# Issue order of small vector loads, adaptive-modulation loads and partial sums around the first projection of a two-layer attention, convolution and FFN trunk

A Trainium2 kernel in Tile, reviewed for correctness before it was run.

## The reference

~~~python
import math
import jax, jax.numpy as jnp
from jax import lax
import numpy as np
D_MODEL = 1024
BATCH = 1
SEQ = 256
DEPTH = 2
N_HEADS = 8
HEAD_DIM = 64
ATTN_WIDTH = N_HEADS * HEAD_DIM
ROT_DIM = HEAD_DIM // 4
ROPE_THETA = 500000.0
MOBA_BLOCK = 256
MOBA_TOPK = 3
Q_CHUNK = 32
CONV_WIDTH = D_MODEL // 2
CONV_KERNEL = 31
D_FF = 4 * D_MODEL
IN_COLS = 3 * ATTN_WIDTH + 2 * CONV_WIDTH + 2 * D_MODEL
DN_ALPHA = (2 * DEPTH) ** 0.25
DN_BETA = (8 * DEPTH) ** -0.25
ADA_SCALE = 0.1
LN_EPS = 1e-5
NEG_INF = -1e30
kernel_name = "hybrid_moba_conformer_gated_deepnorm"
def layer_norm(x, g, b):
    xf = x.astype(jnp.float32)
    mu = jnp.mean(xf, -1, keepdims=True)
    var = jnp.mean(jnp.square(xf - mu), -1, keepdims=True)
    return ((xf - mu) * lax.rsqrt(var + LN_EPS)).astype(x.dtype) * g + b
def partial_rope(x, cos, sin):
    half = ROT_DIM // 2
    x1, x2, rest = x[..., :half], x[..., half:ROT_DIM], x[..., ROT_DIM:]
    return jnp.concatenate([x1 * cos - x2 * sin, x2 * cos + x1 * sin, rest], -1)
def moba_attention(q, k, v):
    B, H, S, hd = q.shape
    n_blk = -(-S // MOBA_BLOCK)
    pad = n_blk * MOBA_BLOCK - S
    kp = jnp.pad(k, ((0, 0), (0, 0), (0, pad), (0, 0)))
    vp = jnp.pad(v, ((0, 0), (0, 0), (0, pad), (0, 0)))
    kb = kp.reshape(B, H, n_blk, MOBA_BLOCK, hd)
    vb = vp.reshape(B, H, n_blk, MOBA_BLOCK, hd)
    k_mean = jnp.mean(kb.astype(jnp.float32), axis=3).astype(q.dtype)
    topk = min(MOBA_TOPK, n_blk)
    scale = hd ** -0.5
    n_chunks = S // Q_CHUNK
    q_chunks = jnp.moveaxis(q.reshape(B, H, n_chunks, Q_CHUNK, hd), 2, 0)
    b_idx = jnp.arange(B)[:, None, None, None]
    h_idx = jnp.arange(H)[None, :, None, None]
    blk_ids = jnp.arange(n_blk)
    def attend_chunk(args):
        ci, qc = args
        q_pos = ci * Q_CHUNK + jnp.arange(Q_CHUNK)
        own = (ci * Q_CHUNK) // MOBA_BLOCK
        gate = jnp.einsum('bhqd,bhnd->bhqn', qc, k_mean, preferred_element_type=jnp.float32)
        gate = jnp.where(blk_ids < own, gate, NEG_INF)
        _, sel = lax.top_k(gate, topk)
        sel_ok = jnp.arange(topk) < own
        k_sel = kb[b_idx, h_idx, sel]
        v_sel = vb[b_idx, h_idx, sel]
        s_sel = jnp.einsum('bhqd,bhqjtd->bhqjt', qc, k_sel, preferred_element_type=jnp.float32) * scale
        s_sel = jnp.where(sel_ok[:, None], s_sel, NEG_INF)
        k_own = lax.dynamic_slice_in_dim(kp, own * MOBA_BLOCK, MOBA_BLOCK, axis=2)
        v_own = lax.dynamic_slice_in_dim(vp, own * MOBA_BLOCK, MOBA_BLOCK, axis=2)
        s_own = jnp.einsum('bhqd,bhtd->bhqt', qc, k_own, preferred_element_type=jnp.float32) * scale
        k_pos = own * MOBA_BLOCK + jnp.arange(MOBA_BLOCK)
        s_own = jnp.where(k_pos[None, :] <= q_pos[:, None], s_own, NEG_INF)
        logits = jnp.concatenate([s_sel.reshape(B, H, Q_CHUNK, topk * MOBA_BLOCK), s_own], -1)
        p = jax.nn.softmax(logits, axis=-1).astype(v.dtype)
        p_sel = p[..., :topk * MOBA_BLOCK].reshape(B, H, Q_CHUNK, topk, MOBA_BLOCK)
        p_own = p[..., topk * MOBA_BLOCK:]
        return (jnp.einsum('bhqjt,bhqjtd->bhqd', p_sel, v_sel)
                + jnp.einsum('bhqt,bhtd->bhqd', p_own, v_own))
    out = lax.map(attend_chunk, (jnp.arange(n_chunks), q_chunks))
    return jnp.moveaxis(out, 0, 2).reshape(B, H, S, hd)
def conformer_conv(glu_in, dw_w, dw_b, ln_g, ln_b, w_pw):
    a, g = jnp.split(glu_in, 2, axis=-1)
    h = a * jax.nn.sigmoid(g)
    h = lax.conv_general_dilated(h, dw_w[:, None, :], window_strides=(1,),
                                 padding=[(CONV_KERNEL - 1, 0)],
                                 dimension_numbers=('NWC', 'WIO', 'NWC'),
                                 feature_group_count=CONV_WIDTH) + dw_b
    h = jax.nn.silu(layer_norm(h, ln_g, ln_b))
    return h @ w_pw
def mixer(u, cos, sin, w_in, w_attn_br, dw_w, dw_b, cln_g, cln_b, w_conv_pw, w_out):
    B, S, _ = u.shape
    proj = u @ w_in
    splits = [ATTN_WIDTH, 2 * ATTN_WIDTH, 3 * ATTN_WIDTH,
              3 * ATTN_WIDTH + 2 * CONV_WIDTH, 3 * ATTN_WIDTH + 2 * CONV_WIDTH + D_MODEL]
    q, k, v, glu_in, g_attn, g_conv = jnp.split(proj, splits, axis=-1)
    q = partial_rope(q.reshape(B, S, N_HEADS, HEAD_DIM), cos, sin).transpose(0, 2, 1, 3)
    k = partial_rope(k.reshape(B, S, N_HEADS, HEAD_DIM), cos, sin).transpose(0, 2, 1, 3)
    v = v.reshape(B, S, N_HEADS, HEAD_DIM).transpose(0, 2, 1, 3)
    attn = moba_attention(q, k, v).transpose(0, 2, 1, 3).reshape(B, S, ATTN_WIDTH)
    y_attn = attn @ w_attn_br
    y_conv = conformer_conv(glu_in, dw_w, dw_b, cln_g, cln_b, w_conv_pw)
    merged = jax.nn.sigmoid(g_attn) * y_attn + jax.nn.sigmoid(g_conv) * y_conv
    return merged @ w_out
def setup_inputs(seed: int = 0) -> dict:
    key = jax.random.key(seed)
    ks = jax.random.split(key, 20)
    f32 = jnp.float32
    L, D, A, C = DEPTH, D_MODEL, ATTN_WIDTH, CONV_WIDTH
    nrm = lambda k, shape, s: jax.random.normal(k, shape, f32) * s
    return {
        "x": jax.random.normal(ks[0], (BATCH, SEQ, D), f32),
        "c": jax.random.normal(ks[1], (BATCH, D), f32),
        "positions": jnp.broadcast_to(jnp.arange(SEQ, dtype=jnp.int32), (BATCH, SEQ)),
        "w_in": nrm(ks[2], (L, D, IN_COLS), D ** -0.5),
        "w_attn_br": nrm(ks[3], (L, A, D), A ** -0.5),
        "conv_dw_w": nrm(ks[4], (L, CONV_KERNEL, C), CONV_KERNEL ** -0.5),
        "conv_dw_b": nrm(ks[5], (L, C), 0.02),
        "conv_ln_g": 1.0 + nrm(ks[6], (L, C), 0.02),
        "conv_ln_b": nrm(ks[7], (L, C), 0.02),
        "w_conv_pw": nrm(ks[8], (L, C, D), C ** -0.5),
        "w_out": nrm(ks[9], (L, D, D), DN_BETA * D ** -0.5),
        "w_ada": nrm(ks[10], (L, D, 6 * D), ADA_SCALE * D ** -0.5),
        "b_ada": nrm(ks[11], (L, 6 * D), 0.02),
        "ln_mix_g": 1.0 + nrm(ks[12], (L, D), 0.02),
        "ln_mix_b": nrm(ks[13], (L, D), 0.02),
        "w_up": nrm(ks[14], (L, D, D_FF), D ** -0.5),
        "w_down": nrm(ks[15], (L, D_FF, D), DN_BETA * D_FF ** -0.5),
        "ln_ffn_g": 1.0 + nrm(ks[16], (L, D), 0.02),
        "ln_ffn_b": nrm(ks[17], (L, D), 0.02),
    }
def reference(x, c, positions, w_in, w_attn_br, conv_dw_w, conv_dw_b, conv_ln_g, conv_ln_b,
              w_conv_pw, w_out, w_ada, b_ada, ln_mix_g, ln_mix_b, w_up, w_down,
              ln_ffn_g, ln_ffn_b):
    inv_freq = ROPE_THETA ** (-jnp.arange(0, ROT_DIM, 2, dtype=jnp.float32) / ROT_DIM)
    ang = positions.astype(jnp.float32)[..., None] * inv_freq
    cos = jnp.cos(ang)[:, :, None, :].astype(x.dtype)
    sin = jnp.sin(ang)[:, :, None, :].astype(x.dtype)
    c_act = jax.nn.silu(c)
    for l in range(DEPTH):
        ada = c_act @ w_ada[l] + b_ada[l]
        sh1, sc1, gt1, sh2, sc2, gt2 = [t[:, None, :] for t in jnp.split(ada, 6, axis=-1)]
        u = x * (1.0 + sc1) + sh1
        y = mixer(u, cos, sin, w_in[l], w_attn_br[l], conv_dw_w[l], conv_dw_b[l],
                  conv_ln_g[l], conv_ln_b[l], w_conv_pw[l], w_out[l])
        x = layer_norm(DN_ALPHA * x + (1.0 + gt1) * y, ln_mix_g[l], ln_mix_b[l])
        u = x * (1.0 + sc2) + sh2
        h = jnp.square(jax.nn.relu(u @ w_up[l])) @ w_down[l]
        x = layer_norm(DN_ALPHA * x + (1.0 + gt2) * h, ln_ffn_g[l], ln_ffn_b[l])
    return x
_drawn_inputs = setup_inputs
def setup_inputs(seed=0):
    import zlib
    import numpy as np
    out = dict(_drawn_inputs(seed))
    spreads = {}
    factors = {'conv_dw_b': 7.338, 'conv_ln_g': 8.0, 'conv_ln_b': 8.0}
    for name, (base, spread) in spreads.items():
        noise = np.random.default_rng([zlib.crc32(name.encode()), seed]).standard_normal(out[name].shape)
        drawn = base * np.exp(spread * noise) if base else spread * noise
        out[name] = __import__('jax').numpy.asarray(drawn.astype(out[name].dtype))
    for name, factor in factors.items():
        out[name] = (out[name] * factor).astype(out[name].dtype)
    return out
~~~

## The kernel before

This version passed the check below.

Parts that the change does not touch are left out, as marked.

~~~python
import math
from contextlib import ExitStack
import numpy as _np0
import concourse.bass as bass
import concourse.tile as tile
from concourse import mybir
from concourse._compat import with_exitstack
from concourse.masks import make_identity
F32 = mybir.dt.float32
F32R = mybir.dt.float32r
BF16 = mybir.dt.bfloat16
I32 = mybir.dt.int32
AF = mybir.ActivationFunctionType
ALU = mybir.AluOpType
AX = mybir.AxisListType
PSUM = bass.MemoryType.PSUM
D = 1024
KT = 8
S = 256
L = 2
ATT = 512
NH = 8
HD = 64
ROT = 16
THETA = 500000.0
CW = 512
CK = 31
DFF = 4096
ALPHA = (2 * L) ** 0.25
EPS = 1e-5
RING = 8
RAW = 5
ADA_MIX = 2.0
ADA_BUFS = 3
CONV_GAP = (0.35, 0.35)
WARM = (12, 6, 10)
ACT_TAPS = (30, 15)
NORM_PRIO = 300
FFN_WAIT = 16
ATTN_GAP = (3.0, 1.6)
ATTN_WAIT = (0.0, 1.0)
CONV_LAG = (1.0, 3.0)
ROPE_GAP = (0.8, 0.3)
ROPE_PRIO = 300
ADA_GAP = 0.8
ATTN_AT = ((0, 1, 2, 3), (0, 1, 2, 3))
MIX_AT = (11, 9)
FFN_AT = (11, 10)
HTR_AT = ((4, 6), (4, 6))
GATE_LAG = 0.5
MAX_PRIO = 100
EXP_PRIO = 100
LATE = (0, 3)
ADA_PRIO = 0
PT_PRIO = 100
CL_PRIO = 100
ADA_LAG = 1.0
ADA_FFN = 1.2
H = [slice(0, 128), slice(128, 256)]
class Background:
# ... lines 61 to 63 left out
    def add(self, gen, after=0.0):
        self.gens.append([gen, self.now + after])
    def step(self):
        self.now += 1.0
        for e in list(self.gens):
            while e[1] <= self.now:
                try:
                    e[1] += next(e[0])
                except StopIteration:
                    self.gens.remove(e)
                    break
    def finish(self, gen, until=None):
        for e in list(self.gens):
            if e[0] is gen and until is None:
                self.gens.remove(e)
        while until is None or not until():
            if next(gen, self) is self:
                break
class Stream:
    def __init__(self, nc, raw, split, units, order):
        self.nc, self.raw, self.split, self.units, self.order = nc, raw, split, units, order
        self.behind = ()
        self.splits = []
        self.live = {}
        self.made = 0
        self.taken = 0
    def make(self):
        nc = self.nc
        src = self.units[self.made]
        w = self.raw.tile([128, 1024], F32, name=f"w{self.made}", tag="raw")
        v = w if len(src.shape) == 2 else w.rearrange("p (k n) -> p k n", k=src.shape[1])
        nc.sync.dma_start(v, src)
        wh = self.split.tile([128, 1024], F32R, name=f"wh{self.made}", tag="wh")
        wl = self.split.tile([128, 1024], F32R, name=f"wl{self.made}", tag="wl")
        a = nc.scalar.activation(wh, w, AF.Copy)
        b = nc.vector.tensor_tensor(wl, w, wh.bitcast(F32), op=ALU.subtract)
        for i, j in zip((a, b), self.behind):
            self.order(i, j)
        self.behind = ()
        self.splits.append(b)
        self.live[self.made] = (wh, wl)
        self.made += 1
    def fill(self):
        while len(self.live) < RING and self.made < len(self.units):
            self.make()
    def made_last(self, n):
        return self.splits[len(self.splits) - n:]
    def window(self, n):
        while self.made < self.taken + n:
            self.make()
        ids = list(range(self.taken, self.taken + n))
        self.taken += n
        assert all(i in self.live for i in ids)
        return ids
    def done(self, i):
        del self.live[i]
        self.fill()
@with_exitstack
def trunk_kernel(ctx: ExitStack, tc: tile.TileContext, x_in, c_in, positions, w_in, w_attn_br,
                 conv_dw_w, conv_dw_b, conv_ln_g, conv_ln_b, w_conv_pw, w_out, w_ada, b_ada,
                 ln_mix_g, ln_mix_b, w_up, w_down, ln_ffn_g, ln_ffn_b, out):
    nc = tc.nc
    pool = lambda name, bufs, **kw: ctx.enter_context(tc.tile_pool(name=name, bufs=bufs, **kw))
# ... lines 127 to 140 left out
    def bank(name, p=mm):
        return p.tile([128, 512], F32, name=name, tag="bank")
    ident = const.tile([128, 128], F32, name="ident")
    make_identity(nc, ident)
    identb = const.tile([128, 128], BF16, name="identb")
    nc.vector.tensor_copy(identb, ident)
    maskb = const.tile([128, 128], BF16, name="maskb")
# ... lines 148 to 150 left out
    selb = const.tile([128, 128], F32R, name="selb")
    ones = const.tile([128, 128], F32R, name="ones")
    one32 = const.tile([128, 32], F32, name="one32")
    nc.gpsimd.memset(one32, 0.0)
    nc.gpsimd.memset(one32[:, 0:1], 1.0)
    mhalf = const.tile([128, 1], F32, name="mhalf")
    nc.gpsimd.memset(mhalf, -0.5)
    hconv = const.tile([128, 4, CK - 1 + S], F32, name="hconv")
    nc.gpsimd.memset(hconv[:, :, 0:CK - 1], 0.0)
    crow = t_p.tile([KT, 128], F32, name="crow", tag="t")
    nc.sync.dma_start(crow, c_in.rearrange("o (j p) -> (o j) p", p=128))
    xall = const.tile([128, 2, D], F32, name="xall")
    xt = [xall[:, h, :] for h in range(2)]
    def load_x(i):
        nc.sync.dma_start(xall[:, :, 256 * i:256 * i + 256],
                          x_in[0, :, 256 * i:256 * i + 256].rearrange("(h p) n -> p h n", p=128))
    def load_ada0(k0, nk, p, tag):
        src = w_ada[0, :, 0:2 * D].rearrange("(j p) (v n) -> p j v n", p=128, v=2)
        blocks = []
        for j in range(0, KT, 4 // nk):
            t = p.tile([128, 4 // nk, 2, 128 * nk], F32, name=f"ada0_{k0}{j}", tag=tag)
            for v in range(2):
                nc.sync.dma_start(t[:, :, v, :], src[:, j:j + 4 // nk, v, 128 * k0:128 * (k0 + nk)])
            blocks += [t[:, i] for i in range(4 // nk)]
        return blocks
    load_x(0)
    ada0 = load_ada0(0, 1, g_p, "g")
    brow = t_p.tile([48, 128], F32, name="brow", tag="t")
    nc.scalar.dma_start(brow, b_ada[0:1, :].rearrange("o (j p) -> (o j) p", p=128))
    rows, taps = [], []
    posi = const.tile([128, 2], I32, name="posi")
    def vector_loads(l, engine):
        r = t_p.tile([92, 128], F32, name=f"rows{l}", tag="t")
        rows.append(r)
        t = t_p.tile([4 * CK, 128], F32, name=f"taps{l}", tag="t")
        taps.append(t)
        o = 0
        for v, n in ((b_ada, 48), (ln_mix_g, 8), (ln_mix_b, 8), (ln_ffn_g, 8), (ln_ffn_b, 8),
                     (conv_ln_g, 4), (conv_ln_b, 4), (conv_dw_b, 4)):
            engine.dma_start(r[o:o + n, :], v[l:l + 1, :].rearrange("o (j p) -> (o j) p", p=128))
            o += n
            yield
        engine.dma_start(t, conv_dw_w[l].rearrange("j (q p) -> (j q) p", p=128))
        yield
        if l == 0:
            for h in range(2):
                engine.dma_start(posi[:, h:h + 1], positions[0:1, H[h]].rearrange("o p -> p o"))
                yield
    def load_vectors(l):
        for _ in vector_loads(l, nc.sync):
            pass
    cpad = const.tile([128, KT, 32], F32, name="cpad")
    nc.vector.memset(cpad, 0.0)
    cb = bank("cb", tr)
    nc.tensor.transpose(cb[:, 0:KT], crow, ident[:KT, :KT])
    chalf = const.tile([128, KT], F32, name="chalf")
    nc.scalar.activation(chalf, cb[:, 0:KT], AF.Copy, scale=0.5)
    cth = const.tile([128, KT], F32, name="cth")
    made_c = nc.scalar.activation(cth, chalf, AF.Tanh)
    ccol = const.tile([128, KT], F32, name="ccol")
    nc.vector.scalar_tensor_tensor(ccol, cth, 1.0, chalf, op0=ALU.add, op1=ALU.mult)
    nc.vector.tensor_copy(cpad[:, :, 0:1].rearrange("p k o -> p (k o)"), ccol)
    b0 = bank("b0", tr)
    nc.tensor.transpose(b0[:, 0:16], brow[0:16, :], ident[:16, :16])
    bcol = const.tile([128, 16], F32, name="bcol")
# ... lines 216 to 218 left out
    def row_units(w, k0, n, c0):
        for k in range(k0, k0 + n):
            units.append(w[k * 128:(k + 1) * 128, c0:c0 + 1024])
    def pair_units(w, kts, c0):
        for k in range(0, kts, 2):
            units.append(w[k * 128:(k + 2) * 128, c0:c0 + 512].rearrange("(k p) n -> p k n", p=128))
    for l in range(L):
        if l == 0:
            for k in range(0, 8, 2):
                row_units(w_in[l], k, 1, 1536)
                units.append(w_in[l, k * 128:(k + 2) * 128, 0:512].rearrange("(k p) n -> p k n", p=128))
                row_units(w_in[l], k + 1, 1, 1536)
            row_units(w_in[l], 0, 8, 512)
# ... lines 232 to 248 left out
    def order(later, earlier):
        tc.add_manual_dep(later.ins, earlier.ins.name,
                          mybir.DependencyInfo(mybir.DependencyClass.NoSync, mybir.DependencyReason.DATA), reason="order")
    ws = Stream(nc, raw_p, split_p, units, order)
    def rowmm(b, lh, ll, wh, wl, first, last):
        nc.tensor.matmul(b, lh, wh, start=first, stop=False, skip_group_check=True)
        nc.tensor.matmul(b, lh, wl, start=False, stop=False, skip_group_check=True)
        return nc.tensor.matmul(b, ll, wh, start=False, stop=last, skip_group_check=True)
    def colmm(b, wh, wl, rh, rl, first, last):
        nc.tensor.matmul(b, wh, rh, start=first, stop=False, skip_group_check=True)
        nc.tensor.matmul(b, wh, rl, start=False, stop=False, skip_group_check=True)
        nc.tensor.matmul(b, wl, rh, start=False, stop=last, skip_group_check=True)
    def place(instrs, n):
        places.append([n, instrs])
    def placed(m):
        for p in list(places):
            p[0] -= 1
            if p[0] <= 0:
                for t in p[1]:
                    order(t, m)
                places.remove(p)
    def row_phase(ids, h, lhs, banks, first=True, last=True, release=False):
# ... lines 271 to 280 left out
    def col_group(ids, rhs, banks):
        for n, i in enumerate(ids):
# ... lines 283 to 290 left out
                        o = o.rearrange("p (h t) -> p h t", h=2)
                    colmm(o, wh[:, fs], wl[:, fs], rh, rl, first and f % 2 == 0, last)
            ws.done(i)
            bg.step()
    def transpose4(src, name, made=None):
        b = bank(name, tr)
        for i in range(4):
            t = nc.tensor.transpose(b[:, 128 * i:128 * i + 128], src[:, 128 * i:128 * i + 128], ident)
            if made is not None:
                made.append(t)
        return b
    adac = [const.tile([128, 48], F32, name=f"adac{l}") for l in range(L)]
    def ada_load(l, v, c, q):
        n0 = v * D + 512 * c
        t = ada_p.tile([128, 2, 512], F32, name=f"ada{l}{v}{c}{q}", tag="ada")
        return t, nc.sync.dma_start(t, w_ada[l, q * 256:(q + 1) * 256, n0:n0 + 512].rearrange("(j p) n -> p j n", p=128))
    def ada_part(b, srcs, first, last, loads=()):
        for j, src in enumerate(srcs):
            m = nc.tensor.matmul(b[32 * j:32 * j + 32, :], cpad[:, (0 if first else 4) + j, :], src,
                       start=first, stop=last, tile_position=(0, 32 * j))
            for d in loads:
                tc.add_manual_dep(m.ins, d.ins.name,
                                  mybir.DependencyInfo(mybir.DependencyClass.Sync, mybir.DependencyReason.DATA), reason="together")
    def ada_copy(b, name):
        e = t_p.tile([128, b.shape[1]], F32, name=f"adae{name}", tag="t")
        with tc.high_priority(ADA_PRIO):
            return e, nc.scalar.activation(e, b, AF.Copy)
    def ada_pe_chunk(l, v, c):
        tiles = []
        for q in range(4):
            tiles.append(ada_load(l, v, c, q))
            yield ADA_GAP
            if q == 1:
                b = bank(f"adab{l}{v}{c}", tr)
            if q % 2:
                ada_part(b, [tiles[q - 1 + j // 2][0][:, j % 2] for j in range(4)], q == 1, q == 3,
                         loads=[t[1] for t in tiles[q - 1:]])
        e, _ = ada_copy(b, f"{l}{v}{c}")
        yield ADA_LAG
        return e
    def ada_pe_cols(l, v):
        for c in range(2):
            e = yield from ada_pe_chunk(l, v, c)
            b = transpose4(e, f"adat{l}{v}{c}").rearrange("p (f r) -> p f r", r=128)
            o = adac[l][:, v * 8 + 4 * c:v * 8 + 4 * c + 4]
            with tc.high_priority(ADA_PRIO):
                nc.vector.tensor_reduce(o, b[:, :, 0:128:32], axis=AX.X, op=ALU.add)
            nc.vector.tensor_tensor(o, o, cols[l]["b_ada"][:, v * 8 + 4 * c:v * 8 + 4 * c + 4], op=ALU.add)
            yield 0.0
    def gate_tile(l, v, hold):
        t = gt_p.tile([128, D], F32, name=f"gt{l}{v}", tag="gt")
        nc.sync.dma_start(t, b_ada[l:l + 1, v * D:(v + 1) * D].partition_broadcast(128))
        hold[l, v] = t
        return t
    def gate_rows(t, c, sel, e):
        hi = t_p.tile([128, 512], F32R, name="gh", tag="t")
        lo = t_p.tile([128, 512], F32R, name="gl", tag="t")
        with tc.high_priority(ADA_PRIO):
            nc.scalar.activation(hi, e, AF.Copy)
            nc.vector.tensor_tensor(lo, e, hi.bitcast(F32), op=ALU.subtract)
        yield GATE_LAG
        b = bank("gtb", tr)
        nc.tensor.matmul(b, sel, hi, start=True, stop=False)
# ... lines 354 to 357 left out
    def ada_pe_gate(l, v, hold):
        t = gate_tile(l, v, hold)
        for c in range(2):
            e = yield from ada_pe_chunk(l, v, c)
            yield from gate_rows(t, c, selb, e)
            yield 0.0
    def ada_dve_cols(l, v):
        acc = [c_p.tile([128, D], F32, name=f"adaa{l}{v}{i}", tag="c") for i in range(2)]
        for j in range(8):
            for i in range(2):
                src = ada_p.tile([128, D], F32, name=f"ada{l}{v}{j}{i}", tag="ada")
                nc.sync.dma_start(src, w_ada[l, 128 * j:128 * j + 128, (v + i) * D:(v + i + 1) * D])
                if j == 0:
                    order(nc.vector.tensor_scalar(acc[i], src, ccol[:, 0:1], None, op0=ALU.mult), made_u[0])
                else:
                    nc.vector.scalar_tensor_tensor(acc[i], src, ccol[:, j:j + 1], acc[i], op0=ALU.mult, op1=ALU.add)
                yield ADA_FFN
        yield ADA_LAG
        b = bank(f"adar{l}{v}", tr)
        for i in range(4):
            nc.tensor.matmul(b[32 * i:32 * i + 32, :], one32, acc[i // 2][:, 512 * (i % 2):512 * (i % 2) + 512],
                             start=True, stop=True, tile_position=(0, 32 * i))
        e = t_p.tile([128, 512], F32, name=f"adae{l}{v}", tag="t")
        nc.scalar.activation(e, b, AF.Copy)
        yield ADA_LAG
        b = transpose4(e, f"adat{l}{v}").rearrange("p (f r) -> p f r", r=128)[:, :, 0:128:32].rearrange("p f r -> p r f")
        o = adac[l][:, v * 8:v * 8 + 16].rearrange("p (r f) -> p r f", f=4)
        nc.vector.tensor_tensor(o, b, cols[l]["b_ada"][:, v * 8:v * 8 + 16].rearrange("p (r f) -> p r f", f=4), op=ALU.add)
        ready.add((l, v))
        yield 0.0
    def ada_dve_gate(l, v, hold, before=None, gap=None):
        acc = c_p.tile([128, D], F32, name=f"adaa{l}{v}", tag="c")
        for j in range(8):
            src = ada_p.tile([128, D], F32, name=f"ada{l}{v}{j}", tag="ada")
            nc.sync.dma_start(src, w_ada[l, 128 * j:128 * j + 128, v * D:(v + 1) * D])
            if j == 0:
                i = nc.vector.tensor_scalar(acc, src, ccol[:, 0:1], None, op0=ALU.mult)
                if made_u[0] is not None:
                    order(i, made_u[0])
            else:
                nc.vector.scalar_tensor_tensor(acc, src, ccol[:, j:j + 1], acc, op0=ALU.mult, op1=ALU.add)
            yield gap or ADA_FFN
        while before in hold:
            yield 1.0
        t = gate_tile(l, v, hold)
        yield ADA_LAG
        for c in range(2):
            yield from gate_rows(t, c, ones, acc[:, 512 * c:512 * c + 512])
            yield 0.0
    gts, made_u, ready = {}, [None], set()
    places = []
    def chain(*gens):
        for g in gens:
            yield from g
    def u_tiles():
        return (u_p.tile([128, 2, KT, 128], F32R, name="uh", tag="uh"), u_p.tile([128, 2, KT, 128], F32R, name="ul", tag="ul"))
    def make_u(u, h, G, B, at):
        uh, ul = u
        for c in range(2):
# ... lines 417 to 419 left out
            f = t_p.tile([128, 4, 128], F32, name="uf", tag="t")
# ... lines 421 to 426 left out
    def rstd_of(var, name):
        ve = s_p.tile([128, 1], F32, name="ve", tag="ve")
        nc.vector.tensor_scalar(ve, var, EPS, None, op0=ALU.add)
        r = s_p.tile([128, 1], F32, name="rstd", tag="rstd")
        nc.gpsimd.tensor_tensor(r, ve, mhalf, op=ALU.pow)
        return r
    def norm_half(h, banks, gt, gb=None):
        st = s_p.tile([128, 2, 6], F32, name="st", tag="st")
        for c in range(2):
            cs = slice(512 * c, 512 * c + 512)
            t = t_p.tile([128, 512], F32, name="ygt", tag="t")
# ... lines 438 to 440 left out
        ag = s_p.tile([128, 2], F32, name="ag", tag="ag")
        nc.vector.bn_aggr(ag, st)
        r = rstd_of(ag[:, 1:2], "r")
        if gb is not None:
            nc.vector.scalar_tensor_tensor(xt[h], xt[h], ag[:, 0:1], gb[0], op0=ALU.subtract, op1=ALU.mult)
            nc.vector.scalar_tensor_tensor(xt[h], xt[h], r, gb[1], op0=ALU.mult, op1=ALU.add)
            return
        for c in range(2):
            cs = slice(512 * c, 512 * c + 512)
            n = nc.vector.tensor_scalar(xt[h][:, cs], xt[h][:, cs], ag[:, 0:1], r, op0=ALU.subtract, op1=ALU.mult)
        for i in ws.made_last(LATE[h]):
            order(i, n)
    def affine_half(h, gb, after=None):
        i = nc.vector.tensor_tensor(xt[h], xt[h], gb[0], op=ALU.mult)
        if after is not None:
            order(i, after)
        nc.vector.tensor_tensor(xt[h], xt[h], gb[1], op=ALU.add)
    def load_gb(g, b, l):
        r = []
        for v in (g, b):
            t = a_p.tile([128, D], F32, name="lngb", tag="a")
            nc.sync.dma_start(t, v[l:l + 1, :].partition_broadcast(128))
            r.append(t)
        return r
    def gain_bias(l, v_sc, v_sh, g, b):
        sc, sh = adac[l][:, v_sc * 8:v_sc * 8 + 8], adac[l][:, v_sh * 8:v_sh * 8 + 8]
        G = cols_p.tile([128, 8], F32, name="G", tag="G")
        B = cols_p.tile([128, 8], F32, name="B", tag="B")
        nc.vector.scalar_tensor_tensor(G, sc, 1.0, g, op0=ALU.add, op1=ALU.mult)
        nc.vector.scalar_tensor_tensor(B, sc, 1.0, b, op0=ALU.add, op1=ALU.mult)
        nc.vector.tensor_tensor(B, B, sh, op=ALU.add)
        return G, B
    def conv_steps(l, hold):
        C = cols[l]
        acc = c_p.tile([128, 4, S], F32, name="acc", tag="c")
# ... lines 476 to 479 left out
        for j in range(1, CK):
            for g in range(2):
                qs = range(2 * g, 2 * g + 2)
                turn += ACT_TAPS[l]
                if turn >= 2 * (CK - 1):
                    turn -= 2 * (CK - 1)
                    p = t_p.tile([128, 2, S], F32, name="tap", tag="t")
# ... lines 487 to 489 left out
                else:
                    for q in qs:
                        nc.vector.scalar_tensor_tensor(acc[:, q, :], hconv[:, q, j:j + S], w(j, q), acc[:, q, :], op0=ALU.mult, op1=ALU.add)
                yield CONV_GAP[l]
        yield CONV_LAG[l]
        ch = c_p.tile([128, 4, S], F32R, name="ch", tag="c")
        cl = c_p.tile([128, 4, S], F32R, name="cl", tag="c")
        hold["conv"] = (ch, cl)
        for h in range(2):
# ... lines 499 to 501 left out
            cn = t_p.tile([128, 512], F32, name="cn", tag="t")
            with tc.high_priority(CL_PRIO):
                st = s_p.tile([128, 6], F32, name="cst", tag="cst")
                nc.vector.bn_stats(st, b)
                ag = s_p.tile([128, 2], F32, name="cag", tag="cag")
                nc.vector.bn_aggr(ag, st)
                r = rstd_of(ag[:, 1:2], "cr")
                nc.vector.tensor_scalar(cn, b, ag[:, 0:1], r, op0=ALU.subtract, op1=ALU.mult)
            yield 1.0
            b = transpose4(cn, "cbk")
            z = t_p.tile([128, 4, 128], F32, name="cz", tag="t")
# ... lines 513 to 515 left out
            th = t_p.tile([128, 4, 128], F32, name="cth", tag="t")
# ... lines 517 to 520 left out
            nc.vector.tensor_tensor(cl[:, :, H[h]], th, hi.bitcast(F32), op=ALU.subtract)
            yield 0.0
    def attn_steps(l, qkT, vs, hold):
        qT, kT = qkT
        ah = c_p.tile([128, 4, S], F32R, name="ah", tag="c")
        al = c_p.tile([128, 4, S], F32R, name="al", tag="c")
# ... lines 527 to 529 left out
        def scores(p):
            sb = []
            for e in range(2):
                es = slice(64 * e, 64 * e + 64)
                b = bank(f"s{e}")
                sb.append(b)
                nc.tensor.matmul(b[:, 0:128], qT[es, p, 0:128], kT[es, p, 0:128], start=True, stop=False, skip_group_check=True)
                nc.tensor.matmul(b[:, 128:384], qT[es, p, 128:256], kT[es, p, :], start=False, stop=False, skip_group_check=True)
# ... lines 538 to 540 left out
            mx = s_p.tile([128, 4], F32, name="mx", tag="mx")
# ... lines 542 to 546 left out
        def exps(p):
            sm = s_p.tile([128, 4], F32, name="sm", tag="sm")
            Ps[p] = []
            for e in range(2):
                t = t_p.tile([128, 384], F32, name="P", tag="t")
                Ps[p].append(t)
                for i in range(2):
                    n = 2 * e + i
# ... lines 555 to 563 left out
        def transposes(p):
            PTs[p] = []
            for e in range(2):
# ... lines 567 to 569 left out
                t = t_p.tile([128, 384], F32, name="PT", tag="t")
                with tc.high_priority(PT_PRIO):
                    nc.scalar.activation(t, b[:, 0:384], AF.Copy)
                PTs[p].append(t)
        def values(p):
            o = bank("av", tr)
# ... lines 576 to 585 left out
        for n in range(4 + offs[-1]):
            for k in reversed(range(len(stages))):
                if 0 <= n - offs[k] < 4:
                    stages[k](n - offs[k])
            yield ATTN_GAP[l]
    def rope(qk, h, part):
        v = qk[:, part * 512:part * 512 + 512].rearrange("p (n d) -> p n d", d=HD)
        t = t_p.tile([128, 8, 16], F32, name="rp", tag="t")
        w = t_p.tile([128, 8, 16], F32, name="rw", tag="t")
# ... lines 595 to 599 left out
    def rope_steps(l, qkt, qkT):
        for c in range(2):
            for h in range(2):
                b = transpose4(qkt[h][:, 512 * c:512 * c + 512], "qktr")
                nc.scalar.activation(qkT[c][:, :, H[h]], b.rearrange("p (q t) -> p q t", q=4), AF.Copy,
                                     scale=1.0 if c else -(HD ** -0.5))
            yield ROPE_GAP[l]
    def glu_gate(h, c, a, g):
        th = t_p.tile([128, 256], F32, name="gth", tag="t")
# ... lines 609 to 615 left out
    def first_proj(u):
        uh, ul = u
        bk = [[bank(f"p{n}{h}") for n in range(3)] for h in range(2)]
        G = const.tile([128, 2, 8], F32, name="G0")
        last = [None]
        def pe(m):
            if last[0] is not None:
                order(m, last[0])
            last[0] = m
        def first_x(i):
            xb = bank("xtr", tr)
            for h in range(2):
                for k in range(2):
                    pe(nc.tensor.transpose(xb[:, 256 * h + 128 * k:256 * h + 128 * k + 128],
                                           xt[h][:, 256 * i + 128 * k:256 * i + 128 * k + 128], ident))
            xs = t_p.tile([128, 2, 2, 128], F32, name="xs", tag="t")
            c = nc.scalar.activation(xs, xb.rearrange("p (h k t) -> p h k t", h=2, k=2), AF.Copy)
            if i == 0:
                order(c, made_c)
            return xs
        def busy(n):
            for _ in range(n):
                pe(nc.tensor.matmul(bk[1][2][:, 0:128], identb, identb, start=True, stop=True, skip_group_check=True))
        def dve_sum(blocks, n):
            a = t_p.tile([128, *blocks[0].shape[1:]], F32, name="adap", tag="t")
            for j in range(n):
                if j == 0:
                    nc.vector.tensor_scalar(a, blocks[0], ccol[:, 0:1], None, op0=ALU.mult)
                else:
                    nc.vector.scalar_tensor_tensor(a, blocks[j], ccol[:, j:j + 1], a, op0=ALU.mult, op1=ALU.add)
            return a
        def ada_sums(k0, srcs):
            w = srcs[0][1].shape[2]
            b = bank(f"adabs{k0}", tr)[:, 0:w]
            for n in range(0, len(srcs), 2):
                for r in range(4):
                    v, j = r // 2, r % 2
                    c, t = srcs[n + j]
                    pe(nc.tensor.matmul(b[32 * r:32 * r + 32, :], c, t[:, v, :], start=n == 0, stop=n + 2 == len(srcs),
                                        tile_position=(0, 32 * r)))
            e = t_p.tile([128, w], F32, name=f"adaes{k0}", tag="t")
            return e, nc.scalar.activation(e, b, AF.Copy)
        def first_u(k0, nk, e):
            b = bank(f"adats{k0}", tr)[:, 0:128 * nk]
# ... lines 660 to 668 left out
            for k in range(nk):
# ... lines 670 to 675 left out
                f = t_p.tile([128, 2, 128], F32, name="uf", tag="t")
                nc.vector.tensor_scalar(f, x, g[:, 1, k:k + 1], g[:, 0, k:k + 1], op0=ALU.mult, op1=ALU.add)
                made.append((a, nc.vector.tensor_tensor(ul[:, :, k0 + k, :], f, hi.bitcast(F32), op=ALU.subtract)))
            return made
        def first_mm(kk):
            wh, wl = ws.live[ids[kk]]
            qh, ql = ws.live[ids["q", kk // 2]]
            cs = slice(512 * (kk % 2), 512 * (kk % 2) + 512)
            for n in range(2):
                for part in range(3):
                    l = (uh, ul, uh)[part]
                    for h in range(2):
                        for c in range(2) if n == 0 else (2,):
                            r = (wh, wh, wl)[part][:, 512 * c:512 * c + 512] if c < 2 else (qh, qh, ql)[part][:, cs]
                            pe(nc.tensor.matmul(bk[h][c], l[:, h, kk, :], r, start=kk == 0 and part == 0,
                                                stop=kk == 7 and part == 2, skip_group_check=True))
                            yield
        def run(g, n=None):
            for _ in range(n or 1000):
                if next(g, g) is g:
                    break
        xss, ids, blocks, rows, made = {}, {}, {0: ada0}, {}, {}
        cp = lambda k: cpad[:, k, :]
        def unit(name, behind=()):
            ws.behind = behind
            ids[name] = ws.window(1)[0]
        def units_of(k0, nk):
            m = made[k0]
            unit(k0, (rows[k0][1], m[0][1]))
            if k0 % 2 == 0:
                unit(("q", k0 // 2), m[-1])
            for k in range(k0 + 1, k0 + nk):
                unit(k)
        def sums(k0):
            t = blocks[k0]
            rows[k0] = ada_sums(k0, [(cp(5), t[5]), (cp(6), t[6]), (cp(7), t[7]), (one32, part[k0])])
        part = {}
        small = vector_loads(0, nc.scalar)
        with tc.high_priority():
            xss[0] = first_x(0)
            busy(WARM[0])
            rows[0] = ada_sums(0, [(cp(k), ada0[k]) for k in range(KT)])
            busy(WARM[1])
            made[0] = first_u(0, 1, rows[0][0])
        for _ in range(6):
            next(small, None)
        units_of(0, 1)
        blocks[1] = load_ada0(1, 1, g_p, "g")
        for _ in small:
            pass
        groups = ((1, 1), (2, 2), (4, 2), (6, 2))
        todo = first_mm(0)
        for n, (k0, nk) in enumerate(groups):
            with tc.high_priority():
                part[k0] = dve_sum(blocks[k0], 5)
            if k0 > 1:
                run(todo, 6)
                with tc.high_priority():
                    xss[k0 // 2] = first_x(k0 // 2)
            run(todo, 12 if k0 == 1 else None if k0 == 2 else 6)
            with tc.high_priority():
                sums(k0)
            run(todo, 4)
            with tc.high_priority():
                made[k0] = first_u(k0, nk, rows[k0][0])
            run(todo)
            units_of(k0, nk)
            if n + 1 < len(groups):
                k, m = groups[n + 1]
                load_x(k // 2)
                blocks[k] = load_ada0(k, m, *((g_p, "g") if k == 4 else (c_p, "c")))
            if nk == 2:
                run(first_mm(k0))
            todo = first_mm(k0 + nk - 1)
            for d in {2: (0, 1, ("q", 0)), 4: (2, 3, ("q", 1)), 6: (4, 5, ("q", 2))}.get(k0, ()):
                del ws.live[ids[d]]
        run(todo)
        for d in (6, 7, ("q", 3)):
            del ws.live[ids[d]]
        return bk
    def mixer(l, u):
        uh, ul = u
        lhs = lambda n, h: (uh[:, h, n, :], ul[:, h, n, :])
        hold = {}
        qkt = [a_p.tile([128, 1024], F32, name=f"qk{h}", tag="a") for h in range(2)]
        vs = a_p.tile([128, 2, 512], F32, name="vs", tag="a")
# ... lines 762 to 837 left out
        qkT = [a_p.tile([128, 4, S], F32, name=n, tag="a") for n in ("qT", "kT")]
# ... lines 839 to 842 left out
        for g in range(4):
# ... lines 844 to 846 left out
            t = g_p.tile([128, 4, S], F32, name="gate", tag="g")
            gates.append(t)
            for i in range(2):
                nc.scalar.activation(t[:, 2 * i:2 * i + 2, :], b[i].rearrange("p (f t) -> p f t", f=2), AF.Tanh, scale=0.5)
        merged = []
        for br in range(2):
# ... lines 853 to 859 left out
            for g in range(2):
# ... lines 861 to 867 left out
                if br == 1:
                    a = gates[g]
                    mh = a_p.tile([128, 4, S], F32R, name="mh", tag="a")
                    ml = a_p.tile([128, 4, S], F32R, name="ml", tag="a")
                    for i in range(2):
# ... lines 873 to 875 left out
                        nc.vector.scalar_tensor_tensor(ml[:, v, :], a[:, v, :], 0.5, mh[:, v, :].bitcast(F32), op0=ALU.mult, op1=ALU.subtract)
                    merged.append((mh, ml))
        return merged
    def out_proj(l, merged):
        ids = ws.window(8)
        lhs = lambda n, h: (merged[n // 4][0][:, n % 4, H[h]], merged[n // 4][1][:, n % 4, H[h]])
        for h in range(2):
            b = [bank("o0"), bank("o1")]
            row_phase(ids, h, lhs, b, release=h == 1)
            yield h, b
    def relu2_split(src, hh, hl, view):
        r = t_p.tile([128, 512], F32, name="relu", tag="t")
        nc.scalar.activation(r, src, AF.Relu)
        q = t_p.tile([128, 512], F32, name="relusq", tag="t")
        nc.scalar.activation(q, r, AF.Square)
        if hh is not None:
            q = view(q)
            nc.scalar.activation(hh, q, AF.Copy)
            nc.vector.tensor_tensor(hl, q, hh.bitcast(F32), op=ALU.subtract)
        return q
    def ffn(l, u):
        uh, ul = u
        lhs = lambda n, h: (uh[:, h, n, :], ul[:, h, n, :])
        hid = {}
        def hid_tiles(b):
            hid[b] = (g_p.tile([128, 2, 4, 128], F32R, name="hh", tag="g"), g_p.tile([128, 2, 4, 128], F32R, name="hl", tag="g"))
# ... lines 902 to 916 left out
        def down(b):
            return lambda n, h: (hid[b][0][:, h, n, :], hid[b][1][:, h, n, :])
        ids = ws.window(4)
        for h in range(2):
# ... lines 921 to 944 left out
        for h in range(2):
            if h == 1 and l == L - 1:
                last_rows(ids, both, acc[h])
                return
            row_phase(ids, h, both, acc[h], first=False, last=True, release=h == 1)
            yield h, acc[h]
    cols = []
    cc = const.tile([128, 2, 16], F32, name="cc")
    ss = const.tile([128, 2, 16], F32, name="ss")
    def vector_cols(l):
        b = bank(f"vb{l}", tr)
        nc.tensor.transpose(b[:, 0:92], rows[l], ident[:92, :92])
        nc.tensor.transpose(b[:, 128:128 + 4 * CK], taps[l], ident[:4 * CK, :4 * CK])
        t = const.tile([128, 92 + 4 * CK], F32, name=f"vc{l}")
# ... lines 959 to 965 left out
        half = const.tile([128, 8], F32, name=f"vh{l}")
        nc.vector.tensor_scalar(half, t[:, 80:88], 0.5, None, op0=ALU.mult)
        names["cg2"], names["cb2"] = half[:, 0:4], half[:, 4:8]
        cols.append(names)
    def late_setup():
        inv = (THETA ** (-_np0.arange(0, ROT, 2, dtype=_np0.float32) / ROT)).astype(_np0.float32)
        sel = t_p.tile([128, 128], F32, name="sel", tag="t")
# ... lines 973 to 977 left out
        posf = t_p.tile([128, 2], F32, name="posf", tag="t")
        nc.vector.tensor_copy(posf, posi)
        invf = t_p.tile([128, 8], F32, name="invf", tag="t")
        for i in range(8):
            nc.gpsimd.memset(invf[:, i:i + 1], float(inv[i]))
        ang = t_p.tile([128, 2, 8], F32, name="ang", tag="t")
        for h in range(2):
            nc.vector.tensor_scalar(ang[:, h, :], invf, posf[:, h:h + 1], None, op0=ALU.mult)
        turns = t_p.tile([128, 2, 8], F32, name="turns", tag="t")
# ... lines 987 to 999 left out
        mag = t_p.tile([128, 2, 8], F32, name="mag", tag="t")
# ... lines 1001 to 1006 left out
    def last_rows(ids, lhs, banks):
        gt, gb = gts[L - 1, 5], last_gb
        x = xt[1]
        st = const.tile([128, 4, 6], F32, name="stl")
        def add(b, cs, scale):
            t = t_p.tile([128, 512], F32, name="ygt", tag="t")[:, 0:cs.stop - cs.start]
# ... lines 1013 to 1026 left out
        ag = s_p.tile([128, 2], F32, name="ag", tag="ag")
# ... lines 1028 to 1033 left out
        for n, cs in enumerate(parts):
            if n < 2:
                gain(parts[n + 1])
            nc.vector.scalar_tensor_tensor(x[:, cs], x[:, cs], r, gb[1][:, cs], op0=ALU.mult, op1=ALU.add)
            nc.sync.dma_start(out[0, H[1], cs], x[:, cs])
    last_gb = []
    hold_ada = [None]
    u = u_tiles()
    for l in range(L):
# ... lines 1043 to 1054 left out
        C = cols[l]
        G, B = gain_bias(l, 4, 3, C["mg"], C["mb"])
# ... lines 1057 to 1068 left out
        for h, b in ffn(l, u):
            if not done:
                bg.finish(ada2, None if l + 1 == L else lambda: (1, 0) in ready)
                done = True
                if l + 1 < L:
                    G, B = gain_bias(l + 1, 1, 0, C["fg"], C["fb"])
# ... lines 1075 to 1079 left out
            if l + 1 == L:
                nc.sync.dma_start(out[0, H[h], :], xt[h])
        if l + 1 < L:
            del gts[l, 5]
            for h in range(2):
                affine_half(h, gb, made_u[0])
_INS = ["x", "c", "positions", "w_in", "w_attn_br", "conv_dw_w", "conv_dw_b", "conv_ln_g", "conv_ln_b",
        "w_conv_pw", "w_out", "w_ada", "b_ada", "ln_mix_g", "ln_mix_b", "w_up", "w_down", "ln_ffn_g", "ln_ffn_b"]
_OUTS = [((1, 256, 1024), "float32")]
def kernel(**inputs):
# ... lines 1090 to 1096 left out
    for name in _INS:
        a = _np.ascontiguousarray(inputs[name])
        arrays[f"in_{name}_dram"] = a
        args.append(nc.dram_tensor(f"in_{name}_dram", a.shape, _mybir.dt.from_np(a.dtype), kind="ExternalInput").ap())
    for i, (shape, dtype) in enumerate(_OUTS):
        dt = _mybir.dt.from_np(_np.dtype(dtype))
        args.append(nc.dram_tensor(f"out_{i}_dram", shape, dt, kind="ExternalOutput").ap())
    with _tile.TileContext(nc) as tc:
        trunk_kernel(tc, *args)
    r = _run(nc, [arrays], core_ids=[0])
    return r.results[0]["out_0_dram"]
~~~

## The change

The change steers the scheduler during start-up so that the first projection gets its data in a chosen order. The eight small row-vector loads go out early on the Activation queue, before the first modulation evacuation. The tap load is pinned behind the first evacuation, and the second position load ahead of the second evacuation. The later modulation loads stay behind the twelve weight loads of the first projection, and each vector-engine partial sum stays behind the newest weight split. All of this is done with order-only edges, and no arithmetic changes.

~~~diff
--- before.py
+++ after.py
@@ -83,17 +83,18 @@
     def __init__(self, nc, raw, split, units, order):
         self.nc, self.raw, self.split, self.units, self.order = nc, raw, split, units, order
         self.behind = ()
         self.splits = []
+        self.loads = []
         self.live = {}
         self.made = 0
         self.taken = 0
     def make(self):
         nc = self.nc
         src = self.units[self.made]
         w = self.raw.tile([128, 1024], F32, name=f"w{self.made}", tag="raw")
         v = w if len(src.shape) == 2 else w.rearrange("p (k n) -> p k n", k=src.shape[1])
-        nc.sync.dma_start(v, src)
+        self.loads.append(nc.sync.dma_start(v, src))
         wh = self.split.tile([128, 1024], F32R, name=f"wh{self.made}", tag="wh")
         wl = self.split.tile([128, 1024], F32R, name=f"wl{self.made}", tag="wl")
         a = nc.scalar.activation(wh, w, AF.Copy)
         b = nc.vector.tensor_tensor(wl, w, wh.bitcast(F32), op=ALU.subtract)
@@ -186,17 +187,15 @@
         taps.append(t)
         o = 0
         for v, n in ((b_ada, 48), (ln_mix_g, 8), (ln_mix_b, 8), (ln_ffn_g, 8), (ln_ffn_b, 8),
                      (conv_ln_g, 4), (conv_ln_b, 4), (conv_dw_b, 4)):
-            engine.dma_start(r[o:o + n, :], v[l:l + 1, :].rearrange("o (j p) -> (o j) p", p=128))
+            d = engine.dma_start(r[o:o + n, :], v[l:l + 1, :].rearrange("o (j p) -> (o j) p", p=128))
             o += n
-            yield
-        engine.dma_start(t, conv_dw_w[l].rearrange("j (q p) -> (j q) p", p=128))
-        yield
+            yield d
+        yield engine.dma_start(t, conv_dw_w[l].rearrange("j (q p) -> (j q) p", p=128))
         if l == 0:
             for h in range(2):
-                engine.dma_start(posi[:, h:h + 1], positions[0:1, H[h]].rearrange("o p -> p o"))
-                yield
+                yield engine.dma_start(posi[:, h:h + 1], positions[0:1, H[h]].rearrange("o p -> p o"))
     def load_vectors(l):
         for _ in vector_loads(l, nc.sync):
             pass
     cpad = const.tile([128, KT, 32], F32, name="cpad")
@@ -302,9 +301,11 @@
     adac = [const.tile([128, 48], F32, name=f"adac{l}") for l in range(L)]
     def ada_load(l, v, c, q):
         n0 = v * D + 512 * c
         t = ada_p.tile([128, 2, 512], F32, name=f"ada{l}{v}{c}{q}", tag="ada")
-        return t, nc.sync.dma_start(t, w_ada[l, q * 256:(q + 1) * 256, n0:n0 + 512].rearrange("(j p) n -> p j n", p=128))
+        d = nc.sync.dma_start(t, w_ada[l, q * 256:(q + 1) * 256, n0:n0 + 512].rearrange("(j p) n -> p j n", p=128))
+        order(d, ws.loads[11])
+        return t, d
     def ada_part(b, srcs, first, last, loads=()):
         for j, src in enumerate(srcs):
             m = nc.tensor.matmul(b[32 * j:32 * j + 32, :], cpad[:, (0 if first else 4) + j, :], src,
                        start=first, stop=last, tile_position=(0, 32 * j))
@@ -639,9 +640,9 @@
         def dve_sum(blocks, n):
             a = t_p.tile([128, *blocks[0].shape[1:]], F32, name="adap", tag="t")
             for j in range(n):
                 if j == 0:
-                    nc.vector.tensor_scalar(a, blocks[0], ccol[:, 0:1], None, op0=ALU.mult)
+                    order(nc.vector.tensor_scalar(a, blocks[0], ccol[:, 0:1], None, op0=ALU.mult), ws.splits[-1])
                 else:
                     nc.vector.scalar_tensor_tensor(a, blocks[j], ccol[:, j:j + 1], a, op0=ALU.mult, op1=ALU.add)
             return a
         def ada_sums(k0, srcs):
@@ -710,20 +711,22 @@
             t = blocks[k0]
             rows[k0] = ada_sums(k0, [(cp(5), t[5]), (cp(6), t[6]), (cp(7), t[7]), (one32, part[k0])])
         part = {}
         small = vector_loads(0, nc.scalar)
+        early = [next(small) for _ in range(8)]
+        order(early[2], made_c)
         with tc.high_priority():
             xss[0] = first_x(0)
             busy(WARM[0])
             rows[0] = ada_sums(0, [(cp(k), ada0[k]) for k in range(KT)])
             busy(WARM[1])
             made[0] = first_u(0, 1, rows[0][0])
-        for _ in range(6):
-            next(small, None)
+        for d in early:
+            order(rows[0][1], d)
+        late = list(small)
+        order(late[0], rows[0][1])
         units_of(0, 1)
         blocks[1] = load_ada0(1, 1, g_p, "g")
-        for _ in small:
-            pass
         groups = ((1, 1), (2, 2), (4, 2), (6, 2))
         todo = first_mm(0)
         for n, (k0, nk) in enumerate(groups):
             with tc.high_priority():
@@ -734,8 +737,10 @@
                     xss[k0 // 2] = first_x(k0 // 2)
             run(todo, 12 if k0 == 1 else None if k0 == 2 else 6)
             with tc.high_priority():
                 sums(k0)
+            if k0 == 1:
+                order(rows[1][1], late[-1])
             run(todo, 4)
             with tc.high_priority():
                 made[k0] = first_u(k0, nk, rows[k0][0])
             run(todo)
~~~

## The check

The check is the build for the chip, then a run in the instruction-level simulator with its race detector on. The run must end, and the outputs must be finite and agree with the reference within bounds. The ways it can end:

A. it passes
B. a data race: two accesses to the same memory (SBUF, PSUM or DRAM) that nothing orders, a PSUM bank conflict among them
C. a semaphore race: a wait that different increments can meet, or an increment or clear that is not ordered with a wait and can change what the wait sees
D. deadlock or hang: instructions wait on each other for ever, whether the build finds the cycle, the simulator stops, or the run times out
E. NaN or inf turns up in an output or on the way
F. wrong values: finite, but they differ from the reference by more than the check allows
G. a read of memory that was never written or still holds another tile's data, or an access out of bounds
H. the build refuses the kernel: no space, an operand or instruction that the hardware rules do not allow, or a check of the builder such as low-precision accumulation
I. the chip stops the program with an error

## The review, before the run

The diff adds scheduling edges and moves the trace position of some DMAs. No shape, operand, PSUM flag or arithmetic instruction changes. The risks are an index that does not exist yet, a cycle in the edges, and slot exhaustion in tag `t`.

**Index `ws.loads[11]`.** This line deserves the least trust. `make()` appends one load per unit.
- `units_of(0,1)` makes units 0 and q0, so 2 so far.
- (1,1) makes one, giving 3. The groups (2,2), (4,2) and (6,2) make three each, giving 6, 9 and 12.
- The `units` list for layer 0 agrees: four rounds of row, pair, row.

Index 11 is therefore the last load of `first_proj`. `ada_load` is reached only through `ada_pe_chunk`, a generator. `Background.add` only stores it, and `step` advances it. `first_proj` shows no `bg.step()`; the visible call is in `col_group`. The index exists unless a left-out line steps the background earlier, which is unlikely.

**Generator counts.** `vector_loads(0, …)` yields 8 rows, 1 taps and 2 positions, so 11. `early` takes 8 and `list(small)` gets 3, so `late[0]` is the taps load and `late[-1]` the second position load. `early[2]` exists. The local dict `rows` in `first_proj` does not shadow the outer list that `vector_loads` closes over. `load_vectors` ignores the yielded values.

**Edges and cycles.** Every call points from later code to earlier code, within one issuing engine.
- ACT: made_c → early[2]; all of early → rows[0][1] → late[0]; late[-1] → rows[1][1].
- DVE: `ws.splits[-1]` → first op of `dve_sum`.
- SP: load 11 → ada loads.

For k0=1 the split is q0's. For k0=2 it is unit 1's, held behind `made[1]`, which needs `part[1]` and not `part[2]`. For k0=4 it is unit 3's. For k0=6 it is unit 5's, the ninth split. With eight slots it reuses unit 0's, freed by `first_mm(0)`, which the `pe` chain places far ahead of `sums(6)`. Raw slots (RAW=5) are freed by earlier splits. No cycle appears.

**NoSync edges hiding a hazard.** The paired instructions touch unrelated tiles: `r` and `cth`, `r` and `e`, `taps` and `e`, `adap` and `wl`, `ada` and `raw`, `posi` and `e`. No data wait depends on these edges. If taps reuses a slot, it is still ordered by the release of the old tile's readers. `vector_cols` still gets its real dependency on the DMAs into `rows` and `taps`.

**Slots of tag `t`.** The first-write order becomes crow, brow, r, xs0, e0, the `first_u` tiles, taps, adap1. Only `r` moved, ahead of xs0. Its first writer `early[0]` waits for nothing computed. At that point about r, xs0, e0 and uf are live, with crow and brow draining. The passing version already held r, taps, xs0 and adap1 together at k0=1, so the peak does not rise.

**Tags `g`, `c`, `ada`.** First-write order is unchanged. `blocks[4]` and `blocks[6]` wait on sums that are earlier in code. The ada loads only start later, and nothing in `first_proj` reads them.

**PSUM.** Banks, start flags and the `pe` chain are untouched. `rows[0][1]` and `rows[1][1]` evacuate their banks a little later, and the data dependencies still guard those banks.

**Semaphores.** Tile generates them all, and a NoSync edge adds none.

**Uninitialised reads.** All 92 rows of `r`, all 124 rows of `taps` and both `posi` columns are still written, because `list(small)` drains the generator.

**Numerics.** Operands and accumulation order are identical.

The residual doubt is the left-out scheduling of `bg` and the unseen slot count of `t_p`.

Chances: A 89%, B 2%, C 1%, D 4%, E 0.5%, F 1%, G 0.5%, H 1.5%, I 0.5%.

Forecast: A

## The result

The version passed the check. It also gave the right result on a Trainium2 chip.

## An earlier try

An earlier version of this change deadlocked:

~~~text
DeadlockException: Deadlock detected!
Tile w5_385 (needed by I-386, InstDMACopy from kernel.py::96) is waiting for a slot of tag 'raw' of pool 'raw' (bufs=5); all of that tag's slots are held by w0_238, w1_244, w2_299, w3_373, w4_379.
Tile ada0_44_398 (needed by I-399, InstDMACopy from kernel.py::174) is waiting for a slot of tag 'g' of pool 'g' (bufs=4); all of that tag's slots are held by ada0_10_250, ada0_14_253, ada0_40_392, ada0_42_395.
Tile ada0_62_499 (needed by I-500, InstDMACopy from kernel.py::174) is waiting for a slot of tag 'c' of pool 'c' (bufs=5); all of that tag's slots are held by ada0_20_306, ada0_22_309, ada0_24_312, ada0_26_315, ada0_60_496.
Tile gt05_2939 (needed by I-2940, InstDMACopy from kernel.py::343) is waiting for a slot of tag 'gt' of pool 'gt' (bufs=1); all of that tag's slots are held by gt02_2313.
If the tiles on a line above must be live at the same time, raise bufs= for their tag or give some of them another tag.
  line 1106, in kernel: with _tile.TileContext(nc) as tc:
~~~

From that version to this one:

~~~diff
--- before.py
+++ after.py
@@ -706,43 +706,46 @@
             if k0 % 2 == 0:
                 unit(("q", k0 // 2), m[-1])
             for k in range(k0 + 1, k0 + nk):
                 unit(k)
         def sums(k0):
             t = blocks[k0]
             rows[k0] = ada_sums(k0, [(cp(5), t[5]), (cp(6), t[6]), (cp(7), t[7]), (one32, part[k0])])
         part = {}
         small = vector_loads(0, nc.scalar)
+        early = [next(small) for _ in range(8)]
+        order(early[2], made_c)
         with tc.high_priority():
             xss[0] = first_x(0)
             busy(WARM[0])
             rows[0] = ada_sums(0, [(cp(k), ada0[k]) for k in range(KT)])
             busy(WARM[1])
             made[0] = first_u(0, 1, rows[0][0])
-        for n, d in enumerate(small):
-            if n < 6:
-                order(rows[0][1], d)
+        for d in early:
+            order(rows[0][1], d)
+        late = list(small)
+        order(late[0], rows[0][1])
         units_of(0, 1)
         blocks[1] = load_ada0(1, 1, g_p, "g")
         groups = ((1, 1), (2, 2), (4, 2), (6, 2))
         todo = first_mm(0)
         for n, (k0, nk) in enumerate(groups):
             with tc.high_priority():
                 part[k0] = dve_sum(blocks[k0], 5)
             if k0 > 1:
                 run(todo, 6)
                 with tc.high_priority():
                     xss[k0 // 2] = first_x(k0 // 2)
             run(todo, 12 if k0 == 1 else None if k0 == 2 else 6)
             with tc.high_priority():
                 sums(k0)
             if k0 == 1:
-                order(rows[1][1], d)
+                order(rows[1][1], late[-1])
             run(todo, 4)
             with tc.high_priority():
                 made[k0] = first_u(k0, nk, rows[k0][0])
             run(todo)
             units_of(k0, nk)
             if n + 1 < len(groups):
                 k, m = groups[n + 1]
                 load_x(k // 2)
                 blocks[k] = load_ada0(k, m, *((g_p, "g") if k == 4 else (c_p, "c")))
~~~

## Which parts matter

Each of these was run through the same check:

- the change without its part at lines 95 to 95 (from `nc.sync.dma_start(v, src)`) of the kernel before: was refused by the build ("IndexError: list index out of range /   line 412, in chain: yield from g /   line 334, in ada_pe_cols: e = yield from ada_pe_chunk(l, v, c)")

## Why

The change adds order-only edges and moves the trace position of a few DMAs, so data dependencies still guard every tile and bank. What could break was the build: an edge that runs against the order in which tiles get slots, or an index that does not exist yet. The runs bear on both.

**Edges against slot order in tag `t`.** The earlier try deadlocked here. In that code order, `rows[0] = ada_sums(0, ...)` comes first. Its tile `e` (tag `t`) is first written by `rows[0][1]`, the evacuation. Only after `made[0] = first_u(...)` did the loop over `small` write `r`, also tag `t`. Then `order(rows[0][1], d)` made the evacuation wait for the first six of those loads.

Tiles of one tag are first written in code order, so the load into `r` had to wait for `e` to be written. The writer of `e` had to wait for that load. That is a cycle with no slot shortage in it, which fits a report that has no line for tag `t`.

The printed lines fit as consequences.
- `w5_385` comes after w0 to w4 in code. The split of w0 is ordered behind `rows[0][1]` through `units_of(0, 1)`, so the five `raw` slots stay held.
- `ada0_10_250` and `ada0_14_253` are read by `dve_sum`, whose first operation is ordered behind `ws.splits[-1]`. For `k0 == 1` that is the split of the first `q` unit, w1. They hold `g` slots ahead of `ada0_44_398`.
- With four `g` slots, `ada0_40` and `ada0_42` must be in the slots of the first two modulation tiles. The matmuls of `rows[0]` had therefore been placed, and the stop lies at or just after the evacuation.

The passing version traces `early = [next(small) for _ in range(8)]` before `first_x(0)`. Now `r` is first written before `xs` and `e`, and `order(rows[0][1], d)` agrees with slot order. The taps tile stays after `e`, and `order(late[0], rows[0][1])` points the same way. The edge on `early[2]` names `made_c`, which is earlier in code. `order(rows[1][1], late[-1])` names a load traced before `rows[1]`.

**The index `ws.loads[11]`.** `units_of` makes 2 + 1 + 3 + 3 + 3 = 12 units, so the index is the last weight load of `first_proj`. The run without the append in `make()` was refused with "IndexError: list index out of range", raised through `ada_pe_chunk`. The line is reached, and the pass shows that twelve loads exist by then. Adding the modulation generator to the background and stepping it inside `first_proj` before the twelfth load could break it (not run).

**`ws.splits[-1]` in `dve_sum`.** `units_of(0, 1)` runs before the first `dve_sum`, so the list is not empty. Each split it names is held behind the previous group's `made`, by its own edge or by the first-write order of tag `wl`, and that `made` does not need the `part` being computed. Moving `dve_sum` above `units_of(0, 1)` would index an empty list (not run).

**Numbers and reads.** `late = list(small)` drains the generator, so taps and both `posi` columns are still written. Operands and accumulation order are unchanged.

**Not settled.** The cycle through tag `t` is read from the code; the report does not name it. The fix changed several things together: the trace position, eight edges in place of six, and the edges on `made_c` and `late[0]`. No run separates them. Nothing shown tells what each edge is worth in time.

## On a chip

This version also gave the right result on a Trainium2 chip, so what stays open is timing: an order edge fixes a load's place in the issue order, not when it lands. The Trainium skill, "DMA: Bandwidth & Descriptors", says that completion is not first-in first-out per issuing engine, so whether the loads arrive in the intended order is shown by nothing here.

## The review in hindsight

The forecast was right. The deciding step was "Every call points from later code to earlier code", checked edge by edge and joined with the first-write order of tag `t`: "Only `r` moved, ahead of xs0. Its first writer `early[0]` waits for nothing computed." The earlier try broke exactly that property, with six edges that pointed from an earlier evacuation to loads traced later.

The count of twelve loads behind `ws.loads[11]` also held, and the run without the append confirms that the line is reached.

One weakness is in the ranking. The review named `ws.loads[11]` as the line that deserves the least trust. The fragile place was the pair of `early = [next(small) for _ in range(8)]` and `order(rows[0][1], d)`: its safety depends on where the generator is advanced. The review had the facts for this but handled tag `t` mainly as a question of how many slots are live. It did not say that an edge against first-write order deadlocks even with slots free.

## What to carry to other kernels

When a change adds order-only edges, list the first writes of each tag in code order and check that no edge, directly or through other waits, makes an earlier first write wait for a later one of the same tag. Such a cycle can leave that tag out of a deadlock report, which then shows only the tags that filled up behind it. Where a generator issues the instructions, check where it is advanced, since that sets the code order. Where a lazily run generator indexes a list built elsewhere, count the entries that exist when it first steps.
